# A change to a kernel

A Trainium2 kernel in Tile. Each change is traced through the code before it is run; then its result is given, and at the end why.

## The inputs

From the reference program:

~~~python
D_MODEL = 1024
BATCH = 1
SEQ = 512
DEPTH = 2
GRID_W = 64
CTX_LEN = 256
HEAD_DIM = 64
MIX_WIDTH = D_MODEL
N_GROUPS = 4
GROUP_WIDTH = MIX_WIDTH // N_GROUPS
DIFF_HEADS = GROUP_WIDTH // HEAD_DIM
DIFF_QK_DIM = HEAD_DIM // 2
SWA_HEADS = GROUP_WIDTH // HEAD_DIM
SWA_KV_HEADS = 2
SWA_GROUP = SWA_HEADS // SWA_KV_HEADS
SWA_WINDOW = 128
SWA_BLOCK = 128
NA_HEADS = GROUP_WIDTH // HEAD_DIM
NA_ROWS_MAX = 8
NA_COLS = 16
SCONV_CH = GROUP_WIDTH
SCONV_WIDTH = 3
D_FF = 2816
FFN_CONV_WIDTH = 3
Q_BLOCK = 128
ROPE_THETA = 10000.0
EPS = 1e-6
NEG_INF = -1e30
A_Q = DIFF_HEADS * 2 * DIFF_QK_DIM
A_K = A_Q
A_V = DIFF_HEADS * HEAD_DIM
A_COLS = A_Q + A_K + A_V
B_Q = SWA_HEADS * HEAD_DIM
B_KV = SWA_KV_HEADS * HEAD_DIM
B_COLS = B_Q + 2 * B_KV
C_W = NA_HEADS * HEAD_DIM
C_COLS = 3 * C_W
D_COLS = 3 * SCONV_CH
IN_COLS = A_COLS + B_COLS + C_COLS + D_COLS
kernel_name = "hybrid_parallel_heads_diffusion_trunk"
_drawn_inputs = setup_inputs
def setup_inputs(seed: int = 0) -> dict:
    key = jax.random.key(seed)
    ks = jax.random.split(key, 24)
    f32 = jnp.float32
    nrm = lambda k, shape, s: jax.random.normal(k, shape, f32) * s
    return {
        "x": nrm(ks[0], (BATCH, SEQ, D_MODEL), 1.0),
        "c": nrm(ks[1], (BATCH, D_MODEL), 1.0),
        "ctx": nrm(ks[2], (BATCH, CTX_LEN, D_MODEL), 1.0),
        "c_ctx": nrm(ks[3], (D_MODEL,), 1.0),
        "norm_mix_w": 1.0 + nrm(ks[4], (DEPTH, D_MODEL), 0.01),
        "norm_ffn_w": 1.0 + nrm(ks[5], (DEPTH, D_MODEL), 0.01),
        "w_mod": nrm(ks[6], (DEPTH, D_MODEL, 6 * D_MODEL), 0.5 * D_MODEL ** -0.5),
        "b_mod": nrm(ks[7], (DEPTH, 6 * D_MODEL), 0.02),
        "w_in": nrm(ks[8], (DEPTH, D_MODEL, IN_COLS), D_MODEL ** -0.5),
        "w_out": nrm(ks[9], (DEPTH, MIX_WIDTH, D_MODEL), MIX_WIDTH ** -0.5),
        "diff_lambda_q1": nrm(ks[10], (DEPTH, DIFF_QK_DIM), 0.1),
        "diff_lambda_k1": nrm(ks[11], (DEPTH, DIFF_QK_DIM), 0.1),
        "diff_lambda_q2": nrm(ks[12], (DEPTH, DIFF_QK_DIM), 0.1),
        "diff_lambda_k2": nrm(ks[13], (DEPTH, DIFF_QK_DIM), 0.1),
        "diff_subln_w": 1.0 + nrm(ks[14], (DEPTH, HEAD_DIM), 0.01),
        "swa_sink": nrm(ks[15], (DEPTH, SWA_HEADS), 0.5),
        "na_rpb": nrm(ks[16], (DEPTH, NA_HEADS, 2 * NA_ROWS_MAX - 1, 2 * NA_COLS - 1), 0.02),
        "sconv_w": nrm(ks[17], (DEPTH, SCONV_WIDTH, SCONV_CH), SCONV_WIDTH ** -0.5),
        "ffn_w_up": nrm(ks[18], (DEPTH, D_MODEL, 2 * D_FF), D_MODEL ** -0.5),
        "ffn_conv_w": nrm(ks[19], (DEPTH, FFN_CONV_WIDTH, 2 * D_FF), FFN_CONV_WIDTH ** -0.5),
        "ffn_conv_b": nrm(ks[20], (DEPTH, 2 * D_FF), 0.02),
        "ffn_w_down": nrm(ks[21], (DEPTH, D_FF, D_MODEL), D_FF ** -0.5),
        "final_norm_w": 1.0 + nrm(ks[22], (D_MODEL,), 0.01),
    }
def setup_inputs(seed=0):
    import zlib
    import numpy as np
    out = dict(_drawn_inputs(seed))
    spreads = {}
    factors = {'norm_mix_w': 8.0,
     'norm_ffn_w': 64.0,
     'diff_lambda_q1': 27.044,
     'diff_lambda_k1': 32.45,
     'diff_lambda_q2': 51.648,
     'diff_lambda_k2': 40.168,
     'diff_subln_w': 64.0,
     'swa_sink': 8.0,
     'na_rpb': 64.0,
     'ffn_conv_b': 56.346,
     'final_norm_w': 31.727}
    for name, (base, spread) in spreads.items():
        noise = np.random.default_rng([zlib.crc32(name.encode()), seed]).standard_normal(out[name].shape)
        drawn = base * np.exp(spread * noise) if base else spread * noise
        out[name] = __import__('jax').numpy.asarray(drawn.astype(out[name].dtype))
    for name, factor in factors.items():
        out[name] = (out[name] * factor).astype(out[name].dtype)
    return out
~~~

## The kernel

This version passes the check below. Parts that the changes do not touch are left out, as marked.

~~~python
import math
from contextlib import ExitStack
import numpy as np
import concourse.bass as bass
import concourse.tile as tile
from concourse import mybir
F32 = mybir.dt.float32
F32R = mybir.dt.float32r
AF = mybir.ActivationFunctionType
ALU = mybir.AluOpType
AX = mybir.AxisListType
D = 1024
KT = 8
SEQ = 512
CTX = 256
T = SEQ + CTX
DEPTH = 2
DFF = 2816
NF = DFF // 128
EPS = 1e-6
NEG = -(2.0 ** 100)
BIG = 2.0 ** 64 * (1 - 2.0 ** -23)
FMAX64 = 2.0 ** 122 * (1 - 2.0 ** -18)
CHUNKS = [(0, 8), (8, 15), (15, 22)]
W0 = [0, 8, 24, 32]
CTYPE = [0, 1, 1, 2]
COFF = [16, 8, 0]
O_BMOD, O_NM, O_NF, O_CONV, O_SCONV, O_LAM, O_SUB, O_SINK = 0, 48, 56, 64, 240, 246, 374, 375
NPAR = 379
SEGS = [(0, SEQ), (SEQ, T)]
HALVES = [(0, SEQ // 2), (SEQ // 2, SEQ)]
def f32v(ap):
    return ap.bitcast(F32)
class Trunk:
    def __init__(self, tc, d, ctx):
        self.tc, self.nc, self.d, self.ctx = tc, tc.nc, d, ctx
        self.n = 0
    def pool(self, name, bufs, **kw):
        return self.tc.tile_pool(name=name, bufs=bufs, **kw)
    def build(self):
        nc, tc, d = self.nc, self.tc, self.d
        ctx = self.ctx
# ... lines 43 to 48 stand in the diff
        self.silc = c.tile([128, KT, 32], F32, name="silc")
        self.par = [c.tile([128, NPAR], F32, name=f"par{l}") for l in range(DEPTH)]
        self.fin = c.tile([128, KT], F32, name="fin")
        self.mod = [c.tile([128, 48, 2], F32, name=f"mod{l}") for l in range(DEPTH)]
        self.amix = [c.tile([128, KT, 2], F32, name=f"amix{l}") for l in range(DEPTH)]
        self.affn = [c.tile([128, KT, 2], F32, name=f"affn{l}") for l in range(DEPTH)]
        self.ident = c.tile([128, 128], F32, name="ident")
        self.identr = c.tile([128, 128], F32R, name="identr")
        self.ones = c.tile([128, 128], F32, name="ones")
        self.ones64 = c.tile([128, 128], F32, name="ones64")
        self.maskb = c.tile([128, 384], F32R, name="maskb")
        self.maskc = c.tile([128, 3, 32], F32, name="maskc")
        self.epst = c.tile([128, 1], F32, name="epst")
        self.epst2 = c.tile([128, 1], F32, name="epst2")
        cc = self.sm.tile([128, KT, 2], F32, name="cc")
        nc.sync.dma_start(out=cc, in_=d["cc"])
        nc.vector.memset(self.silc, 0.0)
        nc.scalar.activation(out=self.silc[:, :, 0:2], in_=cc, func=AF.Silu)
        nc.vector.memset(self.ones, 1.0 / D)
# ... lines 68 to 74 stand in the diff
        x = []
        for k in range(KT):
            x.append(self.xp.tile([128, T], F32, tag="x", name="x"))
            nc.sync.dma_start(out=x[k], in_=d["xT"][:, k])
        for l in range(DEPTH):
            nc.sync.dma_start(out=self.par[l], in_=d["par"][l])
        nc.scalar.copy(out=self.identr, in_=self.ident)
        for h in (0, 1, 4, 5, 2, 3, 6, 7):
            self.mod_half(0, h)
        nc.sync.dma_start(out=self.ones64, in_=d["ones64"])
        nc.sync.dma_start(out=self.maskc, in_=d["maskc"])
        nc.sync.dma_start(out=self.fin, in_=d["fin"])
        mb = self.wp.tile([128, 384], F32, tag="raw", bufs=3, name="mb")
        nc.sync.dma_start(out=mb, in_=d["maskb"])
        nc.scalar.copy(out=self.maskb, in_=mb)
# ... lines 90 to 93 left out
        for l in range(DEPTH):
            need = l < DEPTH - 1
            NT = T if need else SEQ
            fes.close()
            with ExitStack() as es:
                self.mixing_pools(es)
                todo = []
                if l == 0:
                    todo = [lambda h=h: self.mod_half(0, h) for h in range(8, 20)]
# ... lines 103 to 105 left out
            segs = SEGS if need else HALVES
# ... lines 107 to 117 left out
            todo = []
            if need:
                todo = [lambda j=j: self.mod_dve(0, j, 2) for j in range(40, 48)]
# ... lines 121 to 125 left out
            def after(sg, l=l, need=need, x=x, y2=y2):
                if need:
# ... lines 128 to 131 left out
                    if sg[1] <= SEQ:
                        for k in range(KT):
                            nc.sync.dma_start(out=xd[:, k, sg[0]:sg[1]], in_=x[k][:, sg[0]:sg[1]])
                else:
                    self.final(x, sg)
            self.ffn(l, x, y, segs, todo, after)
            y = y2
        fes.close()
    def new_y(self):
# ... lines 141 to 157 stand in the diff
        nc = self.nc
        acc = self.ps.tile([128, 512], F32, tag="pj", bufs=2, name="macc")
        for kh in range(2):
            raw = self.wp.tile([128, 4, 256], F32, tag="raw", bufs=3, name="mraw")
            nc.sync.dma_start(out=raw, in_=self.d["wmod"][h, kh])
            for g in range(4):
                nc.tensor.matmul(acc[32 * g:32 * g + 32, 0:256], lhsT=self.silc[:, kh * 4 + g, :], rhs=raw[:, g, :],
                                 start=(kh == 0), stop=(kh == 1), tile_position=(0, 32 * g))
        ev = self.sm.tile([128, 256], F32, tag="mev", bufs=1, name="mev")
        nc.scalar.copy(out=ev, in_=acc[:, 0:256])
# ... lines 168 to 175 left out
    def mod_dve(self, l, j, kinds):
        nc = self.nc
        raw = self.cp.tile([128, D], F32, tag="mrow", bufs=2, name="mrow")
# ... lines 179 to 192 left out
    def rstd_of(self, x, a, b):
# ... lines 194 to 196 left out
        for k in range(KT):
            sq = self.u.tile([128, T], F32, tag="u", name="sq")
# ... lines 199 to 203 left out
        ms = self.ps.tile([128, 1024], F32, tag="sc", bufs=2, name="ms")
# ... lines 205 to 207 left out
        nc.vector.reciprocal(out=r[:, :n], in_=r[:, :n])
        return r
    def norm(self, x, y, sg, A, sh):
        nc = self.nc
        a, b = sg
        n = b - a
        j = 0 if b <= SEQ else 1
        r = self.rstd_of(x, a, b)
        for k in range(KT):
            t = self.u.tile([128, T], F32, tag="u", name="yt")
            yh, yl = y[k]
            nc.vector.scalar_tensor_tensor(out=t[:, :n], in0=x[k][:, a:b], scalar=A[:, k, j:j + 1],
                                           in1=r[:, :n], op0=ALU.mult, op1=ALU.mult)
            nc.scalar.activation(out=yh[:, a:b], in_=t[:, :n], func=AF.Identity, bias=sh[:, k, j:j + 1])
            nc.vector.scalar_tensor_tensor(out=yl[:, a:b], in0=t[:, :n], scalar=sh[:, k, j:j + 1],
                                           in1=f32v(yh[:, a:b]), op0=ALU.add, op1=ALU.subtract)
# ... lines 224 to 233 left out
    def weights(self, src, kk, fast=False):
        nc = self.nc
        raw = self.wp.tile([128, kk, 128], F32, tag="raw", bufs=3, name="raw")
        nc.sync.dma_start(out=raw, in_=src)
        wh = self.wp.tile([128, kk, 128], F32R, tag="wh", bufs=2, name="wh")
        wl = self.wp.tile([128, kk, 128], F32R, tag="wl", bufs=2, name="wl")
        nc.scalar.copy(out=wh, in_=raw)
# ... lines 241 to 244 left out
        wh, wl = w
# ... lines 246 to 251 left out
    def project(self, l, u, y, segs):
        w = self.weights(self.d["win"][l, u], KT)
        out = []
        for a, b in segs:
            p = self.ps.tile([128, 512], F32, tag="pj", bufs=2, name="pj")
            self.product(p[:, :b - a], w, y, a, b)
            out.append((p, a, b))
        if self.todo:
            self.todo.pop(0)()
        return out
    def evac(self, pr, scale=1.0):
        t = self.hl.tile([128, T], F32, tag="hl", name="ev")
        for p, a, b in pr:
            self.nc.scalar.activation(out=t[:, a:b], in_=p[:, :b - a], func=AF.Copy, scale=scale)
        return t
    def rotate(self, t, kind):
        nc = self.nc
        step = 8 if kind == 0 else 16
        mask = [i ^ step for i in range(32)]
        s = self.hl.tile([128, T], F32, tag="hl", name="rot")
        tab = self.wp.tile([128, 2, SEQ], F32, tag="raw", bufs=3, name="rope")
        nc.sync.dma_start(out=tab, in_=self.d["rope"][kind])
        nc.vector.stream_shuffle(out=s[:, :SEQ], in_=t[:, :SEQ], mask=mask)
        nc.gpsimd.tensor_tensor(out=t[:, :SEQ], in0=t[:, :SEQ], in1=tab[:, 0], op=ALU.mult)
        nc.vector.tensor_tensor(out=s[:, :SEQ], in0=s[:, :SEQ], in1=tab[:, 1], op=ALU.mult)
# ... lines 277 to 303 stand in the diff
                src = tp[:, :n * 128].rearrange("p (t j e) -> p t j e", j=2, e=64)
                for dd in range(2):
                    nc.scalar.copy(out=vh[:, i0:i0 + n, :, dd, :], in_=src)
                for dd in range(2):
                    nc.vector.tensor_tensor(out=vl[:, i0:i0 + n, :, dd, :], in0=src,
                                            in1=f32v(vh[:, i0:i0 + n, :, dd, :]), op=ALU.subtract)
            else:
# ... lines 311 to 317 stand in the diff
        nc = self.nc
        nm = self.small("nm")
        nc.vector.tensor_reduce(out=nm, in_=reg, axis=AX.X, op=ALU.max, negate=True)
        if sink is not None:
            nm2 = self.small("nm2")
            nc.vector.scalar_tensor_tensor(out=nm2, in0=sink, scalar=-1.0, in1=nm, op0=ALU.mult, op1=ALU.min)
            nm = nm2
        p = self.pp.tile([128, T], F32, tag="p", name="p")
        s = self.small("sum")
        nc.scalar.activation(out=p[:, :nk], in_=reg, func=AF.Exp, bias=nm, accum_out=s)
        if sink is not None:
            e = self.small("esink")
            nc.scalar.activation(out=e, in_=sink, func=AF.Exp, bias=nm)
            s2 = self.small("sum2")
            nc.vector.tensor_tensor(out=s2, in0=s, in1=e, op=ALU.add)
            s = s2
        r = self.small("rec")
        nc.vector.reciprocal(out=r, in_=s)
        return p, r
    def values(self, ps, vs):
# ... lines 338 to 340 left out
        for k0 in range(0, nkt, 2):
            n = min(2, nkt - k0)
            tp = self.ps.tile([128, 512], F32, tag="tp", bufs=1, name="wtp")
# ... lines 344 to 351 left out
            for i in range(n):
                k = k0 + i
                vh, vl = vs[k]
                sl = slice(i * 256, i * 256 + 256)
                nc.tensor.matmul(o[:, :256], lhsT=vh, rhs=wh[:, sl], start=(k == 0), stop=False)
                nc.tensor.matmul(o[:, :256], lhsT=vh, rhs=wl[:, sl], start=False, stop=False)
                nc.tensor.matmul(o[:, :256], lhsT=vl, rhs=wh[:, sl], start=False, stop=(k == nkt - 1))
        return o
    def scores(self, reg, q, ks, last=True):
        for i, k in enumerate(ks):
            self.nc.tensor.matmul(reg, lhsT=q, rhs=k, start=(i == 0), stop=(last and i == len(ks) - 1))
    def put(self, o, ot, q0, q1):
        nc = self.nc
# ... lines 365 to 387 stand in the diff
        init = 0.8 - 0.6 * math.exp(-0.3 * l)
        e = []
        for i in range(2):
            pr = self.sm.tile([128, 32], F32, tag="lp", bufs=2, name="lp")
            a = par[:, O_LAM + 64 * i:O_LAM + 64 * i + 32]
            b = par[:, O_LAM + 64 * i + 32:O_LAM + 64 * i + 64]
            nc.vector.tensor_tensor(out=pr, in0=a, in1=b, op=ALU.mult)
            s = self.small("ls")
            nc.vector.tensor_reduce(out=s, in_=pr, axis=AX.X, op=ALU.add)
            ex = self.small("lx")
            nc.scalar.activation(out=ex, in_=s, func=AF.Exp)
            e.append(ex)
        self.nlam = self.sm.tile([128, 1], F32, tag="nlam", bufs=1, name="nlam")
        nc.vector.tensor_tensor(out=self.nlam, in0=e[1], in1=e[0], op=ALU.subtract)
# ... lines 402 to 605 stand in the diff
                                            scalar=gate[:, m, (0 if b <= SEQ else 1):(1 if b <= SEQ else 2)],
                                            in1=x[m][:, a:b], op0=ALU.mult, op1=ALU.add)
    def w_out(self, l, s, x, sg):
        a, b = sg
        for m in range(KT):
            w = self.weights(self.d["wout"][l, m], KT, b - a == 256)
            p = self.ps.tile([128, 512], F32, tag="pj", bufs=2, name="po")
            self.product(p[:, :b - a], w, s, a, b)
            self.residual(p, x, self.mod[l][:, 16:24], m, a, b)
    def up(self, l, i, gv, y, psegs, segs, NT):
        nc = self.nc
        w = self.weights(self.d["wup"][l, i, gv], KT)
        p = self.ps.tile([128, 1024], F32, tag="sc", bufs=2, name="pu")
        for a, b in psegs:
            self.product(p[:, a:b], w, y, a, b)
        c0 = O_CONV + 4 * (i + NF * gv)
# ... lines 622 to 630 left out
    def ffn(self, l, x, y, segs, todo, after):
        nc = self.nc
        NT = segs[-1][1]
        cseg = SEGS if NT == T else SEGS[:1]
        gate = self.mod[l][:, 40:48]
        for k0, k1 in CHUNKS:
            G = []
            for i in range(k0, k1):
                pseg = segs if i == 0 else cseg
                ug = self.up(l, i, 0, y, pseg, cseg, NT)
                nc.scalar.activation(out=ug[:, :NT], in_=ug[:, :NT], func=AF.Silu)
                uv = self.up(l, i, 1, y, pseg, cseg, NT)
                nc.gpsimd.tensor_tensor(out=uv[:, :NT], in0=ug[:, :NT], in1=uv[:, :NT], op=ALU.mult)
                gt = self.g.tile([128, 2, T], F32R, tag="g", name="g")
# ... lines 645 to 651 stand in the diff
            for sweep in sweeps:
                for m in range(KT):
                    w = self.weights(self.d["wdn"][l, m, :, k0:k1], k1 - k0, sweep[0][1] - sweep[0][0] == 256)
                    for a, b in sweep:
# ... lines 656 to 665 stand in the diff
    rows, cols = (t // 64).astype(f), (t % 64).astype(f)
    rope = np.zeros((2, 128, 2, SEQ), f)
    for kind, dim in ((0, 32), (1, 64)):
        quarter = dim // 4
        freqs = (f(10000.0) ** (-(np.arange(quarter, dtype=f) / f(quarter)))).astype(f)
        for p in range(128):
# ... lines 672 to 677 left out
    maskb = np.zeros((128, 384), f)
# ... lines 679 to 681 left out
    maskc = np.zeros((128, 3, 32), f)
    c = np.arange(128) % 16
    for ty, i in ((0, 0), (1, 1), (2, 3)):
        cq = 16 * i + c[:, None]
        ck = W0[i] + np.arange(32)[None, :]
        st = np.clip(cq - 8, 0, 48)
        maskc[:, ty] = np.where((ck >= st) & (ck < st + 16), 0.0, NEG)
    ones64 = np.zeros((128, 128), f)
# ... lines 690 to 692 left out
def _layout(i):
    A = {k: np.asarray(v) for k, v in i.items()}
    L = DEPTH
# ... lines 696 to 706 left out
    par = np.zeros((L, 128, NPAR), np.float32)
# ... lines 708 to 741 left out
~~~

## The check

Each version is built for the chip and then run in the instruction-level simulator with its race detector on. The run must end, and the outputs must be finite and agree with the reference within bounds. A version can fail by a data race, a semaphore race, a deadlock, NaN or inf, wrong values, a read of memory that it has not written, or a refusal by the build. The simulator fills memory that was never written with NaN and refuses most reads of bytes that still belong to an earlier tile. Tile gives a tile its slot at its first write; tiles of one tag take their slots in the order in which the code first writes them, while other ready work may be reordered; a deadlock over slots is found when the kernel is built.

## Change 1, to the kernel above

~~~diff
--- before.py
+++ after.py
@@ -43,6 +43,7 @@
         self.const = ctx.enter_context(self.pool("const", 1))
         self.wp = ctx.enter_context(self.pool("wp", 1))
         self.s3 = ctx.enter_context(self.pool("s3", 16))
+        self.os = ctx.enter_context(self.pool("os", 3))
         self.sm = ctx.enter_context(self.pool("sm", 1))
         self.ps = ctx.enter_context(self.pool("ps", 1, space=bass.MemoryType.PSUM))
         c = self.const
@@ -68,7 +69,7 @@
         nc.vector.memset(self.epst, EPS)
         nc.vector.memset(self.epst2, EPS / 64)
         xd = tc.dram_tile([128, KT, T], F32, name="xspill")
-        self.od = tc.dram_tile([128, KT, T], F32, name="ospill")
+        self.od = tc.dram_tile([128, KT, 2, T], F32, name="ospill")
         fes = ExitStack()
         self.ffn_pools(fes)
         nc.sync.dma_start(out=self.ident, in_=d["ident"])
@@ -141,17 +142,17 @@
         return [tuple(self.s3.tile([128, T], F32R, tag="s3", name=n) for n in ("yh", "yl")) for _ in range(KT)]
     def mixing_pools(self, es):
         mk = lambda n, b: es.enter_context(self.pool(n, b, reuse_waits="tile"))
-        self.hl = mk("hl", 8)
-        self.stk = mk("stk", 10)
+        self.hl = mk("hl", 4)
+        self.hl2 = mk("hl2", 2)
+        self.stk = mk("stk", 5)
         self.vp = mk("vp", 4)
         self.wt = mk("wt", 2)
         self.cb = mk("cb", 2)
-        self.os = mk("os", 3)
         self.pp = mk("pp", 5)
     def ffn_pools(self, es):
         mk = lambda n, b: es.enter_context(self.pool(n, b, reuse_waits="tile"))
         self.xp = mk("xp", 8)
-        self.g = mk("g", 9)
+        self.g = mk("g", 8)
         self.cp = mk("cp", 1)
         self.u = mk("u", 6)
     def mod_half(self, l, h):
@@ -277,27 +278,30 @@
         nc.vector.tensor_tensor(out=t[:, :SEQ], in0=t[:, :SEQ], in1=s[:, :SEQ], op=ALU.add)
     def split(self, t, NT):
         nc = self.nc
-        h = self.hl.tile([128, T], F32R, tag="hl", name="hh")
-        lo = self.hl.tile([128, T], F32R, tag="hl", name="ll")
-        nc.scalar.copy(out=h[:, :NT], in_=t[:, :NT])
-        nc.vector.tensor_tensor(out=lo[:, :NT], in0=t[:, :NT], in1=f32v(h[:, :NT]), op=ALU.subtract)
-        return h, lo
+        hl = self.hl2.tile([128, 2, T], F32R, tag="hl2", name="hl2")
+        nc.scalar.copy(out=hl[:, 0, :NT], in_=t[:, :NT])
+        nc.vector.tensor_tensor(out=hl[:, 1, :NT], in0=t[:, :NT], in1=f32v(hl[:, 0, :NT]), op=ALU.subtract)
+        return hl
+    def stash(self, t, NT):
+        hl = self.split(t, NT)
+        self.n += 1
+        scr = self.tc.dram_tile([2, 128, T], F32, name=f"qk{self.n}")
+        self.nc.sync.dma_start(out=scr[:, :, :NT].rearrange("s p t -> p s t"), in_=f32v(hl[:, :, :NT]))
+        return scr
     def stack(self, pieces, NT):
-        s = self.stk.tile([128, T], F32R, tag="stk", name="stk")
+        s = self.stk.tile([128, 2, T], F32R, tag="stk", name="stk")
         o = 0
-        for src, p0, n in pieces:
-            self.nc.sync.dma_start(out=f32v(s[o:o + n, :NT]), in_=f32v(src[p0:p0 + n, :NT]))
+        for src in pieces:
+            n = src.shape[0]
+            self.nc.sync.dma_start(out=f32v(s[o:o + n, :, :NT]), in_=src)
             o += n
         return s
-    def v_tiles(self, t, blocks, dup=False):
+    def v_tiles(self, t, blocks, vh, vl, dup=False):
         nc = self.nc
         nb = len(blocks)
-        shape = [128, nb, 2, 2, 64] if dup else [128, nb, 128]
-        vh = self.vp.tile(shape, F32R, tag="v", name="vh")
-        vl = self.vp.tile(shape, F32R, tag="v", name="vl")
         for i0 in range(0, nb, 4):
             n = min(4, nb - i0)
-            tp = self.ps.tile([128, 512], F32, tag="tp", bufs=1, name="vtp")
+            tp = self.ps.tile([128, 512], F32, tag="pj", bufs=2, name="vtp")
             for i in range(n):
                 nc.tensor.transpose(tp[:, i * 128:i * 128 + 128], blocks[i0 + i], self.ident)
             if dup:
@@ -311,7 +315,6 @@
                 src = tp[:, :n * 128].rearrange("p (t e) -> p t e", e=128)
                 nc.scalar.copy(out=vh[:, i0:i0 + n], in_=src)
                 nc.vector.tensor_tensor(out=vl[:, i0:i0 + n], in0=src, in1=f32v(vh[:, i0:i0 + n]), op=ALU.subtract)
-        return vh, vl
     def small(self, name, w=1):
         return self.sm.tile([128, w], F32, tag="small", bufs=48, name=name)
     def soft(self, reg, nk, sink=None):
@@ -365,23 +368,46 @@
         nc.scalar.copy(out=ot[0:64, q0:q1], in_=o[0:64, 0:128])
         nc.vector.tensor_copy(out=ot[64:128, q0:q1], in_=o[64:128, 128:256])
     def mixing(self, l, y, need, todo):
-        nc = self.nc
-        lat, full = SEGS[:1], SEGS
-        qs = full if need else lat
+        qs = SEGS if need else SEGS[:1]
         NQ = T if need else SEQ
+        self.l, self.y, self.qs, self.NQ, self.todo = l, y, qs, NQ, todo
         self.neg_lambda(l)
-        self.todo = todo
-        for P in range(2):
-            self.keep(P, self.group_a(l, P, y, qs, NQ), NQ)
-        self.group_b(l, y, qs, NQ)
-        for P in range(2):
-            self.keep(4 + P, self.group_c(l, P, y, qs, NQ), NQ)
-        for j in range(2):
-            self.keep(6 + j, self.group_d(l, j, y, qs, NQ), NQ)
+        self.kept = {}
+        def mix(attn, prep, n_attn, n_prep):
+            done = 0
+            for i, _ in enumerate(attn):
+                while done * n_attn < (i + 1) * n_prep and next(prep, 0) != 0:
+                    done += 1
+            for _ in prep:
+                pass
+        def chain(*gens):
+            for g in gens:
+                yield from g
+        nt = NQ // 128
+        A = [GroupA(self, P) for P in range(2)]
+        B = GroupB(self)
+        C = [GroupC(self, P) for P in range(2)]
+        Dg = [GroupD(self, j) for j in range(2)]
+        for _ in A[0].prep():
+            pass
+        A[0].load()
+        mix(A[0].attend(), A[1].prep(), nt, 3)
+        A[1].load()
+        mix(A[1].attend(), B.prep(), nt, 4)
+        B.load()
+        mix(B.attend(), chain(C[0].prep(), C[1].prep()), 2 * nt, 6)
+        C[0].load()
+        mix(C[0].attend(), Dg[0].prep(), nt, 3)
+        C[1].load()
+        mix(C[1].attend(), Dg[1].prep(), nt, 3)
         while self.todo:
             self.todo.pop(0)()
-    def keep(self, k, ot, NQ):
-        self.nc.sync.dma_start(out=self.od[:, k, :NQ], in_=ot[:, :NQ])
+    def keep(self, k, ot):
+        if k >= 5:
+            self.kept[k] = ot
+            return
+        hl = self.split(ot, self.NQ)
+        self.nc.sync.dma_start(out=self.od[:, k, :, :self.NQ], in_=f32v(hl[:, :, :self.NQ]))
     def neg_lambda(self, l):
         nc = self.nc
         par = self.par[l]
@@ -402,204 +428,18 @@
         nc.vector.tensor_scalar(out=self.nlam, in0=self.nlam, scalar1=init, scalar2=None, op0=ALU.subtract)
         self.sublw = self.sm.tile([128, 1], F32, tag="sublw", bufs=1, name="sublw")
         nc.vector.tensor_scalar(out=self.sublw, in0=par[:, O_SUB:O_SUB + 1], scalar1=(1.0 - init) / 8, scalar2=None, op0=ALU.mult)
-    def group_a(self, l, P, y, qs, NQ):
-        nc = self.nc
-        st = []
-        for u, scale, segs in ((P, 32 ** -0.5, qs), (2 + P, 1.0, SEGS)):
-            t = self.evac(self.project(l, u, y, segs), scale)
-            self.rotate(t, 0)
-            NT = segs[-1][1]
-            h, lo = self.split(t, NT)
-            order = (h, h, lo, lo) if u < 2 else (h, lo, h, lo)
-            st.append([self.stack([(s, 32 * g, 32) for s in order], NT) for g in range(4)])
-        qst, kst = st
-        t = self.evac(self.project(l, 4 + P, y, SEGS))
-        vh, vl = self.v_tiles(t, [t[:, i * 128:i * 128 + 128] for i in range(6)])
-        ot = self.os.tile([128, T], F32, tag="o", name="oa")
-        for i in range(NQ // 128):
-            lo, hi = (0, T) if i < 4 else (SEQ, T)
-            nk = hi - lo
-            ws = []
-            for hh in range(2):
-                pr = []
-                for m in range(2):
-                    g = 2 * hh + m
-                    sc = self.ps.tile([128, 1024], F32, tag="sc", bufs=2, name="sca")
-                    q = qst[g][:, i * 128:i * 128 + 128]
-                    for a, b in SEGS:
-                        if a >= lo:
-                            self.scores(sc[:, a:b], q, [kst[g][:, a:b]])
-                    pr.append(self.soft(sc[:, lo:hi], nk))
-                (p1, r1), (p2, r2) = pr
-                c2 = self.small("c2")
-                nc.vector.tensor_tensor(out=c2, in0=r2, in1=self.nlam, op=ALU.mult)
-                nc.gpsimd.tensor_scalar(out=p1[:, :nk], in0=p1[:, :nk], scalar1=r1, scalar2=None, op0=ALU.mult)
-                nc.vector.scalar_tensor_tensor(out=p1[:, :nk], in0=p2[:, :nk], scalar=c2, in1=p1[:, :nk],
-                                               op0=ALU.mult, op1=ALU.add)
-                ws.append(p1)
-            kt0 = lo // 128
-            ov = self.values(ws, [(vh[:, k, :], vl[:, k, :]) for k in range(kt0, 6)])
-            self.put(ov, ot, i * 128, i * 128 + 128)
-        sq = self.hl.tile([128, T], F32, tag="hl", name="asq")
-        nc.vector.tensor_scalar(out=sq[:, :NQ], in0=ot[:, :NQ], scalar1=BIG, scalar2=-BIG, op0=ALU.min, op1=ALU.max)
-        nc.scalar.activation(out=sq[:, :NQ], in_=sq[:, :NQ], func=AF.Square)
-        ms = self.ps.tile([128, 1024], F32, tag="sc", bufs=2, name="ams")
-        for a, b in SEGS:
-            if a < NQ:
-                nc.tensor.matmul(ms[:, a:b], lhsT=self.ones64, rhs=sq[:, a:b], start=True, stop=True)
-        nc.vector.tensor_scalar(out=sq[:, :NQ], in0=ms[:, :NQ], scalar1=2.0 ** 122, scalar2=None, op0=ALU.min)
-        r = self.hl.tile([128, T], F32, tag="hl", name="arstd")
-        nc.scalar.activation(out=r[:, :NQ], in_=sq[:, :NQ], func=AF.Sqrt, scale=1.0 / 64, bias=self.epst2)
-        nc.vector.reciprocal(out=r[:, :NQ], in_=r[:, :NQ])
-        nc.vector.scalar_tensor_tensor(out=r[:, :NQ], in0=sq[:, :NQ], scalar=FMAX64, in1=r[:, :NQ],
-                                       op0=ALU.is_lt, op1=ALU.mult)
-        nc.vector.scalar_tensor_tensor(out=ot[:, :NQ], in0=ot[:, :NQ], scalar=self.sublw, in1=r[:, :NQ],
-                                       op0=ALU.mult, op1=ALU.mult)
-        return ot
-    def qk64(self, l, u, y, segs, scale, kind):
-        t = self.evac(self.project(l, u, y, segs), scale)
-        if kind is not None:
-            self.rotate(t, kind)
-        return self.split(t, segs[-1][1])
-    def group_b(self, l, y, qs, NQ):
-        nc = self.nc
-        h, lo = self.qk64(l, 8, y, SEGS, 1.0, 1)
-        kst = [[self.stack([(s, 64 * j, 64), (s, 64 * j, 64)], T) for s in (h, lo)] for j in range(2)]
-        t = self.evac(self.project(l, 9, y, SEGS))
-        vh, vl = self.v_tiles(t, [t[:, i * 128:i * 128 + 128] for i in range(6)], dup=True)
-        vs = lambda j, k: (vh[:, k, j].rearrange("p d e -> p (d e)"), vl[:, k, j].rearrange("p d e -> p (d e)"))
-        for j in range(2):
-            h, lo = self.qk64(l, 6 + j, y, qs, 0.125, 1)
-            qst = [self.stack([(h, 64 * g, 64), (lo, 64 * g, 64)], NQ) for g in range(2)]
-            ot = self.os.tile([128, T], F32, tag="o", name="ob")
-            for i in range(NQ // 128):
-                if i < 4:
-                    b0, b1 = max(i - 1, 0), min(i + 1, 3)
-                    nl = (b1 - b0 + 1) * 128
-                    kts = [4, 5] + list(range(b0, b1 + 1))
-                else:
-                    nl, kts = 0, [4, 5]
-                nk = CTX + nl
-                ws = []
-                for g in range(2):
-                    sc = self.ps.tile([128, 1024], F32, tag="sc", bufs=2, name="scb")
-                    q = qst[g][:, i * 128:i * 128 + 128]
-                    self.scores(sc[:, 256:512], q, [kst[j][0][:, SEQ:T], kst[j][1][:, SEQ:T]])
-                    if nl:
-                        reg = sc[:, 512:512 + nl]
-                        sl = slice(b0 * 128, b0 * 128 + nl)
-                        self.scores(reg, q, [kst[j][0][:, sl], kst[j][1][:, sl]], last=False)
-                        m0 = 128 * (b0 - (i - 1))
-                        nc.tensor.matmul(reg, lhsT=self.identr, rhs=self.maskb[:, m0:m0 + nl], start=False, stop=True)
-                    hd = 2 * j + g
-                    p, r = self.soft(sc[:, 256:256 + nk], nk, self.par[l][:, O_SINK + hd:O_SINK + hd + 1])
-                    nc.vector.tensor_scalar(out=p[:, :nk], in0=p[:, :nk], scalar1=r, scalar2=None, op0=ALU.mult)
-                    ws.append(p)
-                ov = self.values(ws, [vs(j, k) for k in kts])
-                self.put(ov, ot, i * 128, i * 128 + 128)
-            self.keep(2 + j, ot, NQ)
-    def bias_c(self, raw, ty):
-        nc = self.nc
-        f = self.cb.tile([128, 8, 32], F32, tag="bf", bufs=1, name="bf")
-        for r in range(8):
-            nc.gpsimd.tensor_tensor(out=f[:, r], in0=raw[:, r, COFF[ty]:COFF[ty] + 32],
-                                    in1=self.maskc[:, ty], op=ALU.add)
-        bh = self.cb.tile([128, 8, 32], F32R, tag="bh", bufs=3, name="bh")
-        bl = self.cb.tile([128, 8, 32], F32R, tag="bl", bufs=3, name="bl")
-        nc.scalar.copy(out=bh, in_=f)
-        nc.gpsimd.tensor_tensor(out=bl, in0=f, in1=f32v(bh), op=ALU.subtract)
-        return bh, bl
-    def group_c(self, l, P, y, qs, NQ):
-        nc = self.nc
-        t = self.hl.tile([128, T], F32, tag="hl", name="qc")
-        for p, a, b in self.project(l, 10 + P, y, qs):
-            if a == 0:
-                nc.scalar.activation(out=t[:, :SEQ].rearrange("p (i r c) -> p r i c", i=4, r=8),
-                                     in_=p.rearrange("p (r i c) -> p r i c", r=8, i=4), func=AF.Copy, scale=0.125)
-            else:
-                nc.scalar.activation(out=t[:, a:b], in_=p[:, :b - a], func=AF.Copy, scale=0.125)
-        h, lo = self.split(t, NQ)
-        qst = [self.stack([(h, 64 * g, 64), (lo, 64 * g, 64)], NQ) for g in range(2)]
-        h, lo = self.qk64(l, 12 + P, y, SEGS, 1.0, None)
-        kst = [[self.stack([(s, 64 * j, 64), (s, 64 * j, 64)], T) for s in (h, lo)] for j in range(2)]
-        wins = [self.hl.tile([128, T], F32, tag="hl", name="vw") for _ in range(2)]
-        (pl, _, _), (pc, _, _) = self.project(l, 14 + P, y, SEGS)
-        grid = pl.rearrange("p (r c) -> p r c", c=64)
-        nc.scalar.copy(out=wins[0][:, SEQ:T], in_=pc[:, :CTX])
-        for i in range(4):
-            dst = wins[i // 2][:, (i % 2) * 256:(i % 2) * 256 + 256].rearrange("p (r u) -> p r u", u=32)
-            (nc.scalar.copy if i % 2 else nc.vector.tensor_copy)(out=dst, in_=grid[:, :, W0[i]:W0[i] + 32])
-        blocks = [wins[0][:, SEQ + 128 * b:SEQ + 128 * b + 128] for b in range(2)]
-        for i in range(4):
-            for b in range(2):
-                c0 = (i % 2) * 256 + b * 128
-                blocks.append(wins[i // 2][:, c0:c0 + 128])
-        vh, vl = self.v_tiles(t, blocks)
-        rpb = []
-        for g in range(2):
-            raw = self.cb.tile([128, 8, 48], F32, tag="rpb", name="rpb")
-            nc.sync.dma_start(out=raw, in_=self.d["rpb"][l, 2 * P + g])
-            rpb.append(raw)
-        ot = self.os.tile([128, T], F32, tag="o", name="oc")
-        ogrid = ot[:, :SEQ].rearrange("p (r c) -> p r c", c=64)
-        for i in range(NQ // 128):
-            ws = []
-            if i in (0, 1, 3):
-                bias = [self.bias_c(rpb[g], CTYPE[i]) for g in range(2)]
-            for g in range(2):
-                sc = self.ps.tile([128, 1024], F32, tag="sc", bufs=2, name="scc")
-                q = qst[g][:, i * 128:i * 128 + 128]
-                self.scores(sc[:, 0:256], q, [kst[g][0][:, SEQ:T], kst[g][1][:, SEQ:T]])
-                nk = 256
-                if i < 4:
-                    nk = 512
-                    w = [kst[g][s][:, :SEQ].rearrange("p (r c) -> p r c", c=64)[:, :, W0[i]:W0[i] + 32] for s in range(2)]
-                    self.scores(sc[:, 256:512], q, w, last=False)
-                    for s in range(2):
-                        nc.tensor.matmul(sc[:, 256:512], lhsT=self.identr,
-                                         rhs=bias[g][s].rearrange("p r u -> p (r u)"),
-                                         start=False, stop=(s == 1))
-                p, r = self.soft(sc[:, :nk], nk)
-                nc.vector.tensor_scalar(out=p[:, :nk], in0=p[:, :nk], scalar1=r, scalar2=None, op0=ALU.mult)
-                ws.append(p)
-            kts = [0, 1] + ([2 + 2 * i, 3 + 2 * i] if i < 4 else [])
-            ov = self.values(ws, [(vh[:, k, :], vl[:, k, :]) for k in kts])
-            if i < 4:
-                src = ov[:, :256].rearrange("p (h r c) -> p h r c", h=2, r=8)
-                nc.scalar.copy(out=ogrid[0:64, :, 16 * i:16 * i + 16], in_=src[0:64, 0])
-                nc.vector.tensor_copy(out=ogrid[64:128, :, 16 * i:16 * i + 16], in_=src[64:128, 1])
-            else:
-                self.put(ov, ot, i * 128, i * 128 + 128)
-        return ot
-    def group_d(self, l, j, y, qs, NQ):
-        nc = self.nc
-        w = self.par[l][:, O_SCONV + 3 * j:O_SCONV + 3 * j + 3]
-        cg = self.evac(self.project(l, 18 + j, y, qs))
-        z = self.hl.tile([128, T], F32, tag="hl", name="z")
-        for p, a, b in self.project(l, 20 + j, y, qs):
-            nc.vector.tensor_tensor(out=z[:, a:b], in0=p[:, :b - a], in1=cg[:, a:b], op=ALU.mult)
-        cv = self.hl.tile([128, T], F32, tag="hl", name="cv")
-        nc.scalar.activation(out=cv[:, :NQ], in_=z[:, :NQ], func=AF.Copy, scale=w[:, 1:2])
-        for a, b in qs:
-            nc.vector.scalar_tensor_tensor(out=cv[:, a + 1:b], in0=z[:, a:b - 1], scalar=w[:, 0:1],
-                                           in1=cv[:, a + 1:b], op0=ALU.mult, op1=ALU.add)
-            nc.vector.scalar_tensor_tensor(out=cv[:, a:b - 1], in0=z[:, a + 1:b], scalar=w[:, 2:3],
-                                           in1=cv[:, a:b - 1], op0=ALU.mult, op1=ALU.add)
-        ot = self.os.tile([128, T], F32, tag="o", name="od")
-        for p, a, b in self.project(l, 16 + j, y, qs):
-            nc.vector.tensor_tensor(out=ot[:, a:b], in0=p[:, :b - a], in1=cv[:, a:b], op=ALU.mult)
-        return ot
     def load_o(self, NT):
         nc = self.nc
         s = []
         for k in range(KT):
-            o = self.u.tile([128, T], F32, tag="u", name="o")
-            nc.sync.dma_start(out=o[:, :NT], in_=self.od[:, k, :NT])
             g = self.g.tile([128, 2, T], F32R, tag="g", name="og")
-            h, lo = g[:, 0], g[:, 1]
-            nc.scalar.copy(out=h[:, :NT], in_=o[:, :NT])
-            nc.vector.tensor_tensor(out=lo[:, :NT], in0=o[:, :NT], in1=f32v(h[:, :NT]), op=ALU.subtract)
-            s.append((h, lo))
+            if k in self.kept:
+                o = self.kept[k]
+                nc.scalar.copy(out=g[:, 0, :NT], in_=o[:, :NT])
+                nc.vector.tensor_tensor(out=g[:, 1, :NT], in0=o[:, :NT], in1=f32v(g[:, 0, :NT]), op=ALU.subtract)
+            else:
+                nc.sync.dma_start(out=f32v(g[:, :, :NT]), in_=self.od[:, k, :, :NT])
+            s.append((g[:, 0], g[:, 1]))
         return s
     def residual(self, p, x, gate, m, a, b):
         self.nc.vector.scalar_tensor_tensor(out=x[m][:, a:b], in0=p[:, :b - a],
@@ -645,7 +485,7 @@
                 nc.scalar.copy(out=gt[:, 0, :NT], in_=uv[:, :NT])
                 nc.vector.tensor_tensor(out=gt[:, 1, :NT], in0=uv[:, :NT], in1=f32v(gt[:, 0, :NT]), op=ALU.subtract)
                 G.append((gt[:, 0], gt[:, 1]))
-                for _ in range(3 if k0 == 0 else 2):
+                for _ in range(2):
                     if todo:
                         todo.pop(0)()
             sweeps = [[sg] for sg in segs] if k1 == NF else [cseg]
@@ -656,10 +496,258 @@
                         p = self.ps.tile([128, 512], F32, tag="pj", bufs=2, name="pd")
                         self.product(p[:, :b - a], w, G, a, b)
                         self.residual(p, x, gate, m, a, b)
-                    if todo:
+                    if todo and m % 2:
                         todo.pop(0)()
                 if k1 == NF:
                     after(sweep[0])
+class Group:
+    def __init__(self, K):
+        self.K, self.nc, self.l, self.y, self.qs, self.NQ = K, K.nc, K.l, K.y, K.qs, K.NQ
+    def out_tile(self, name):
+        return self.K.os.tile([128, T], F32, tag="o", name=name)
+    def qk(self, u, segs, scale, kind=None):
+        K = self.K
+        t = K.evac(K.project(self.l, u, self.y, segs), scale)
+        if kind is not None:
+            K.rotate(t, kind)
+        return K.stash(t, segs[-1][1])
+    def q64(self, scr):
+        return self.K.stack([scr[s, :, :self.NQ].rearrange("(g d) t -> d g t", d=64) for s in range(2)], self.NQ)
+    def k64(self, scr, j):
+        src = scr[:, 64 * j:64 * j + 64].rearrange("s d t -> d s t")
+        return self.K.stack([src, src], T)
+class GroupA(Group):
+    def __init__(self, K, P):
+        super().__init__(K)
+        self.P = P
+    def prep(self):
+        K, P = self.K, self.P
+        self.qscr = self.qk(P, self.qs, 32 ** -0.5, 0)
+        yield 1
+        self.kscr = self.qk(2 + P, SEGS, 1.0, 0)
+        yield 1
+        t = K.evac(K.project(self.l, 4 + P, self.y, SEGS))
+        v = K.vp.tile([128, 2, 6, 128], F32R, tag="v", name="va")
+        K.v_tiles(t, [t[:, i * 128:i * 128 + 128] for i in range(6)], v[:, 0], v[:, 1])
+        self.v = v
+        yield 1
+    def load(self):
+        self.st = []
+        for scr, parts, NT in ((self.qscr, (0, 0, 1, 1), self.NQ), (self.kscr, (0, 1, 0, 1), T)):
+            self.st.append([self.K.stack([scr[s, 64 * hh:64 * hh + 64, :NT].rearrange("(m d) t -> d m t", d=32)
+                                          for s in parts], NT) for hh in range(2)])
+    def attend(self):
+        K, nc, v = self.K, self.nc, self.v
+        qst, kst = self.st
+        NQ = self.NQ
+        ot = self.out_tile("oa")
+        for i in range(NQ // 128):
+            lo, hi = (0, T) if i < 4 else (SEQ, T)
+            nk = hi - lo
+            ws = []
+            for hh in range(2):
+                pr = []
+                for m in range(2):
+                    sc = K.ps.tile([128, 1024], F32, tag="sc", bufs=2, name="sca")
+                    q = qst[hh][:, m, i * 128:i * 128 + 128]
+                    for a, b in SEGS:
+                        if a >= lo:
+                            K.scores(sc[:, a:b], q, [kst[hh][:, m, a:b]])
+                    pr.append(K.soft(sc[:, lo:hi], nk))
+                (p1, r1), (p2, r2) = pr
+                c2 = K.small("c2")
+                nc.vector.tensor_tensor(out=c2, in0=r2, in1=K.nlam, op=ALU.mult)
+                nc.scalar.activation(out=p1[:, :nk], in_=p1[:, :nk], func=AF.Copy, scale=r1)
+                nc.vector.scalar_tensor_tensor(out=p1[:, :nk], in0=p2[:, :nk], scalar=c2, in1=p1[:, :nk],
+                                               op0=ALU.mult, op1=ALU.add)
+                ws.append(p1)
+            ov = K.values(ws, [(v[:, 0, k], v[:, 1, k]) for k in range(lo // 128, 6)])
+            K.put(ov, ot, i * 128, i * 128 + 128)
+            if i == NQ // 128 - 1:
+                self.norm(ot)
+                K.keep(self.P, ot)
+            yield 1
+    def norm(self, ot):
+        K, nc, NQ = self.K, self.nc, self.NQ
+        sq = K.pp.tile([128, T], F32, tag="p", name="asq")
+        nc.vector.tensor_scalar(out=sq[:, :NQ], in0=ot[:, :NQ], scalar1=BIG, scalar2=-BIG, op0=ALU.min, op1=ALU.max)
+        nc.scalar.activation(out=sq[:, :NQ], in_=sq[:, :NQ], func=AF.Square)
+        ms = K.ps.tile([128, 1024], F32, tag="sc", bufs=2, name="ams")
+        for a, b in self.qs:
+            nc.tensor.matmul(ms[:, a:b], lhsT=K.ones64, rhs=sq[:, a:b], start=True, stop=True)
+        nc.vector.tensor_scalar(out=sq[:, :NQ], in0=ms[:, :NQ], scalar1=2.0 ** 122, scalar2=None, op0=ALU.min)
+        r = K.pp.tile([128, T], F32, tag="p", name="arstd")
+        nc.scalar.activation(out=r[:, :NQ], in_=sq[:, :NQ], func=AF.Sqrt, scale=1.0 / 64, bias=K.epst2)
+        nc.vector.reciprocal(out=r[:, :NQ], in_=r[:, :NQ])
+        nc.vector.scalar_tensor_tensor(out=r[:, :NQ], in0=sq[:, :NQ], scalar=FMAX64, in1=r[:, :NQ],
+                                       op0=ALU.is_lt, op1=ALU.mult)
+        nc.vector.scalar_tensor_tensor(out=ot[:, :NQ], in0=ot[:, :NQ], scalar=K.sublw, in1=r[:, :NQ],
+                                       op0=ALU.mult, op1=ALU.mult)
+class GroupB(Group):
+    def prep(self):
+        K = self.K
+        self.kscr = self.qk(8, SEGS, 1.0, 1)
+        yield 1
+        t = K.evac(K.project(self.l, 9, self.y, SEGS))
+        self.v = [K.vp.tile([128, 6, 2, 2, 64], F32R, tag="v", name="vb") for _ in range(2)]
+        K.v_tiles(t, [t[:, i * 128:i * 128 + 128] for i in range(6)], *self.v, dup=True)
+        yield 1
+        self.qscr = []
+        for j in range(2):
+            self.qscr.append(self.qk(6 + j, self.qs, 0.125, 1))
+            yield 1
+    def load(self):
+        self.kst, self.qst = [None] * 2, [None] * 2
+        for j in range(2):
+            self.kst[j] = self.k64(self.kscr, j)
+            self.qst[j] = self.q64(self.qscr[j])
+    def attend(self):
+        K, nc, l, NQ = self.K, self.nc, self.l, self.NQ
+        vh, vl = self.v
+        for j in range(2):
+            kst, qst = self.kst[j], self.qst[j]
+            ot = self.out_tile("ob")
+            for i in range(NQ // 128):
+                if i < 4:
+                    b0, b1 = max(i - 1, 0), min(i + 1, 3)
+                    nl = (b1 - b0 + 1) * 128
+                    kts = [4, 5] + list(range(b0, b1 + 1))
+                else:
+                    nl, kts = 0, [4, 5]
+                nk = CTX + nl
+                ws = []
+                for g in range(2):
+                    sc = K.ps.tile([128, 1024], F32, tag="sc", bufs=2, name="scb")
+                    q = qst[:, g, i * 128:i * 128 + 128]
+                    K.scores(sc[:, 256:512], q, [kst[:, s, SEQ:T] for s in range(2)])
+                    if nl:
+                        reg = sc[:, 512:512 + nl]
+                        sl = slice(b0 * 128, b0 * 128 + nl)
+                        K.scores(reg, q, [kst[:, s, sl] for s in range(2)], last=False)
+                        m0 = 128 * (b0 - (i - 1))
+                        nc.tensor.matmul(reg, lhsT=K.identr, rhs=K.maskb[:, m0:m0 + nl], start=False, stop=True)
+                    hd = 2 * j + g
+                    p, r = K.soft(sc[:, 256:256 + nk], nk, K.par[l][:, O_SINK + hd:O_SINK + hd + 1])
+                    nc.vector.tensor_scalar(out=p[:, :nk], in0=p[:, :nk], scalar1=r, scalar2=None, op0=ALU.mult)
+                    ws.append(p)
+                vs = [tuple(x[:, k, j].rearrange("p d e -> p (d e)") for x in (vh, vl)) for k in kts]
+                K.put(K.values(ws, vs), ot, i * 128, i * 128 + 128)
+                if i == NQ // 128 - 1:
+                    K.keep(2 + j, ot)
+                yield 1
+class GroupC(Group):
+    def __init__(self, K, P):
+        super().__init__(K)
+        self.P = P
+    def prep(self):
+        K, nc, P, l, y = self.K, self.nc, self.P, self.l, self.y
+        pr = K.project(l, 10 + P, y, self.qs)
+        t = K.hl.tile([128, T], F32, tag="hl", name="qc")
+        for p, a, b in pr:
+            if a == 0:
+                nc.scalar.activation(out=t[:, :SEQ].rearrange("p (i r c) -> p r i c", i=4, r=8),
+                                     in_=p.rearrange("p (r i c) -> p r i c", r=8, i=4), func=AF.Copy, scale=0.125)
+            else:
+                nc.scalar.activation(out=t[:, a:b], in_=p[:, :b - a], func=AF.Copy, scale=0.125)
+        self.qscr = K.stash(t, self.NQ)
+        yield 1
+        self.kscr = self.qk(12 + P, SEGS, 1.0)
+        yield 1
+        (pl, _, _), (pc, _, _) = K.project(l, 14 + P, y, SEGS)
+        wins = [K.hl.tile([128, T], F32, tag="hl", name="vw") for _ in range(2)]
+        grid = pl.rearrange("p (r c) -> p r c", c=64)
+        nc.scalar.copy(out=wins[0][:, SEQ:T], in_=pc[:, :CTX])
+        blocks = [wins[0][:, SEQ + 128 * b:SEQ + 128 * b + 128] for b in range(2)]
+        for i in range(4):
+            dst = wins[i // 2][:, (i % 2) * 256:(i % 2) * 256 + 256]
+            (nc.scalar.copy if i % 2 else nc.vector.tensor_copy)(
+                out=dst.rearrange("p (r u) -> p r u", u=32), in_=grid[:, :, W0[i]:W0[i] + 32])
+            blocks += [dst[:, 0:128], dst[:, 128:256]]
+        self.v = [K.vp.tile([128, 10, 128], F32R, tag="v", name="vc") for _ in range(2)]
+        K.v_tiles(None, blocks, *self.v)
+        yield 1
+    def load(self):
+        K, nc = self.K, self.nc
+        self.qst = self.q64(self.qscr)
+        self.kst = [self.k64(self.kscr, g) for g in range(2)]
+        self.rpb = []
+        for g in range(2):
+            raw = K.cb.tile([128, 8, 48], F32, tag="rpb", name="rpb")
+            nc.sync.dma_start(out=raw, in_=K.d["rpb"][self.l, 2 * self.P + g])
+            self.rpb.append(raw)
+    def bias(self, raw, ty):
+        K, nc = self.K, self.nc
+        f = K.cb.tile([128, 8, 32], F32, tag="bf", bufs=1, name="bf")
+        for r in range(8):
+            nc.gpsimd.tensor_tensor(out=f[:, r], in0=raw[:, r, COFF[ty]:COFF[ty] + 32],
+                                    in1=K.maskc[:, ty], op=ALU.add)
+        bh = K.cb.tile([128, 8, 32], F32R, tag="bh", bufs=3, name="bh")
+        bl = K.cb.tile([128, 8, 32], F32R, tag="bl", bufs=3, name="bl")
+        nc.scalar.copy(out=bh, in_=f)
+        nc.gpsimd.tensor_tensor(out=bl, in0=f, in1=f32v(bh), op=ALU.subtract)
+        return bh, bl
+    def attend(self):
+        K, nc, NQ = self.K, self.nc, self.NQ
+        vh, vl = self.v
+        ot = self.out_tile("oc")
+        ogrid = ot[:, :SEQ].rearrange("p (r c) -> p r c", c=64)
+        for i in range(NQ // 128):
+            ws = []
+            if i in (0, 1, 3):
+                bias = [self.bias(self.rpb[g], CTYPE[i]) for g in range(2)]
+            for g in range(2):
+                sc = K.ps.tile([128, 1024], F32, tag="sc", bufs=2, name="scc")
+                q = self.qst[:, g, i * 128:i * 128 + 128]
+                kst = self.kst[g]
+                K.scores(sc[:, 0:256], q, [kst[:, s, SEQ:T] for s in range(2)])
+                nk = 256
+                if i < 4:
+                    nk = 512
+                    K.scores(sc[:, 256:512], q,
+                             [kst[:, s, :SEQ].rearrange("p (r c) -> p r c", c=64)[:, :, W0[i]:W0[i] + 32]
+                              for s in range(2)], last=False)
+                    for s in range(2):
+                        nc.tensor.matmul(sc[:, 256:512], lhsT=K.identr, rhs=bias[g][s].rearrange("p r u -> p (r u)"),
+                                         start=False, stop=(s == 1))
+                p, r = K.soft(sc[:, :nk], nk)
+                nc.vector.tensor_scalar(out=p[:, :nk], in0=p[:, :nk], scalar1=r, scalar2=None, op0=ALU.mult)
+                ws.append(p)
+            kts = [0, 1] + ([2 + 2 * i, 3 + 2 * i] if i < 4 else [])
+            ov = K.values(ws, [(vh[:, k], vl[:, k]) for k in kts])
+            if i < 4:
+                src = ov[:, :256].rearrange("p (h r c) -> p h r c", h=2, r=8)
+                nc.scalar.copy(out=ogrid[0:64, :, 16 * i:16 * i + 16], in_=src[0:64, 0])
+                nc.vector.tensor_copy(out=ogrid[64:128, :, 16 * i:16 * i + 16], in_=src[64:128, 1])
+            else:
+                K.put(ov, ot, i * 128, i * 128 + 128)
+            if i == NQ // 128 - 1:
+                K.keep(4 + self.P, ot)
+            yield 1
+class GroupD(Group):
+    def __init__(self, K, j):
+        super().__init__(K)
+        self.j = j
+    def prep(self):
+        K, nc, l, j, y, qs, NQ = self.K, self.nc, self.l, self.j, self.y, self.qs, self.NQ
+        w = K.par[l][:, O_SCONV + 3 * j:O_SCONV + 3 * j + 3]
+        cg = K.evac(K.project(l, 18 + j, y, qs))
+        yield 1
+        z = K.hl.tile([128, T], F32, tag="hl", name="z")
+        for p, a, b in K.project(l, 20 + j, y, qs):
+            nc.vector.tensor_tensor(out=z[:, a:b], in0=p[:, :b - a], in1=cg[:, a:b], op=ALU.mult)
+        cv = K.hl.tile([128, T], F32, tag="hl", name="cv")
+        nc.scalar.activation(out=cv[:, :NQ], in_=z[:, :NQ], func=AF.Copy, scale=w[:, 1:2])
+        for a, b in qs:
+            nc.vector.scalar_tensor_tensor(out=cv[:, a + 1:b], in0=z[:, a:b - 1], scalar=w[:, 0:1],
+                                           in1=cv[:, a + 1:b], op0=ALU.mult, op1=ALU.add)
+            nc.vector.scalar_tensor_tensor(out=cv[:, a:b - 1], in0=z[:, a + 1:b], scalar=w[:, 2:3],
+                                           in1=cv[:, a:b - 1], op0=ALU.mult, op1=ALU.add)
+        yield 1
+        ot = self.out_tile("od")
+        for p, a, b in K.project(l, 16 + j, y, qs):
+            nc.vector.tensor_tensor(out=ot[:, a:b], in0=p[:, :b - a], in1=cv[:, a:b], op=ALU.mult)
+        K.keep(6 + j, ot)
+        yield 1
 def _tables():
     f = np.float32
     t = np.arange(SEQ)
~~~

### Trace

1. The hunks, in order.
 - `build`: pool `os` (3 slots) becomes a whole-kernel pool.
 - `ospill`: gains an axis of 2.
 - Pools: `hl` 8 to 4, new `hl2` 2, `stk` 10 to 5, `g` 9 to 8.
 - `split`, `stash`, `stack`: the h/lo pair becomes one `[128, 2, T]` tile, and repartitioning goes through new DRAM tiles `qk{n}`.
 - `v_tiles`: takes its outputs from the caller, and its PSUM tag moves from `tp` to `pj`.
 - `mixing`, `keep`: generators interleave attention with the next group's preparation, and k >= 5 stays in SBUF.
 - Old groups removed; `load_o` reads `od` or `kept`.
 - `ffn`: fewer `todo` pops.
 - New classes GroupA to GroupD.

2. Space. `hl` drops 4*3072 = 12288 B and `hl2` adds 2*6144 = 12288. `stk` goes from 10*3072 to 5*6144, which is equal. `vp` still has a largest tile of 6144 B and 4 slots. Mixing therefore does not grow. In the FFN phase `os` adds 9216 and `g` frees 6144, so growth is 3072 B. Visible tiles there: const about 9184, `wp` 28672, `s3` 49152, `os` 9216, `sm` about 2900, `xp` 24576, `g` 49152, `mrow` 8192, `u` 18432, about 199500 in all. The Trainium skill's SBUF page gives about 208 KiB usable (212992). Left-out tiles (such as parts of `mod_dve`) must fit in roughly 13 KB. The total cannot be completed, and the visible part leaves room.

3. Does the scratch carry the right bytes? `stash` writes `scr[:, :, :NT].rearrange("s p t -> p s t")` from `hl[:, :, :NT]`, so scr[s, p, t] = part s. The old A group used partition 32*g with g = 2*hh+m and orders (h,h,lo,lo) and (h,lo,h,lo). The new `scr[s, 64*hh:64*hh+64, :NT].rearrange("(m d) t -> d m t", d=32)` picks row 64*hh+32*m+d, with parts (0,0,1,1) and (0,1,0,1). For hh=1, m=1 the row is 96+d, as before. Source shape is [32, 2, NT] and destination `s[o:o+n, :, :NT]` has o = 0, 32, 64, 96. They match.

4. `q64`: "(g d) t -> d g t" gives rows 64*g+d, h in partitions 0-63 and lo in 64-127, as the old `stack([(h, 64*g, 64), (lo, 64*g, 64)])`. `k64`: [64, 2, T] twice, so `kst[:, s]` is part s duplicated in both halves, as the old kst[j][s]. Lengths: q scratch is written to `segs[-1][1]`, which is T or SEQ, equal to NQ; C's is stashed with `self.NQ`; k scratches use SEGS, hence all of T. No unwritten column is read. The DRAM-side step over rows is allowed, since only the SBUF side must take partitions from dim 0, and here it does. The scratches are Tile's DRAM tiles with a tracked write before the read, the mechanism of `xspill`.

5. `mix` by hand. A0 with nt=6, n_prep=3: i=0 gives done=1; i=1 tests 6<6, no; i=2 gives 2; i=4 gives 3. `A[1].load()` follows, after every scratch is written. With nt=4: i=0, 1 and 2 run the three. B.prep has 4 yields, chain(C0, C1) 6, D 3, all matching the counts given. The tail `for _ in prep` finishes any generator.

6. Can `v` slots lock? In order the tiles are va0, va1, vb, vb, vc0 x2, vc1 x2, with 4 slots. vc0 takes the va slots, free after A1. vc1 is prepared at `done`=6: for 12 attention steps, i=10 tests 60<66 and runs it, while step i=11 of B still reads vb. With 8 steps, i=6 tests 40<42 and leaves i=7. So in code order vc1's first write precedes the last read of the tiles whose slots it needs. Tile may run other ready work while that write waits. What does the blocked preparation hold? Two `vtp` tiles in `pj`, at most two `vw` tiles in `hl`.

7. What does B's last step need? `sc`, `p`, `small`, `wt`, the `values` output bank, `wtp` on tag `tp`, then `hl2` for `keep(3)`. None of these is `pj` or `hl`. Since `vtp` now uses `pj` instead of `tp`, `wtp` is not queued behind it. B finishes, vb is released, vc1 proceeds. With the old tag this would have been a cycle; as written it closes.

8. `pj` otherwise: `project` fills two tiles, then `self.todo.pop(0)()` may write `macc` on the same tag before `evac` in code order. `evac` needs only `p` and an `hl` slot, so it runs and frees a bank. For `hl` with 4 slots, the tiles of one preparation include D's cg, z and cv, or A's t and rot. C allocates `qc` after its project, and `vw` likewise. Next owners wait on readers that are already in code.

9. `o` slots: oa0, oa1, ob0, ob1, oc0, od0, oc1, od1. `od0` is written while oc0 is being filled; both fit because ob0 is gone. At oc1, od0 is kept and oc0 is released by `keep(4)`. od1 takes that last slot. Three kept tiles (k = 5, 6, 7) fill exactly three slots until `load_o` reads them, and the next layer's oa0 comes after that in code. `os` lives in `ctx`, so closing the mixing pools does not touch them. This closes.

10. `stk` needs 4 for A, 4 for B, 3 for C, against 5 slots; each load comes after the previous group's attention was issued, so waits are on earlier code only. `pp` with 5: four softmax tiles per A step, then `asq` and `arstd` after the reads. `rpb` has 2 slots and 2 tiles per load.

11. Operands. A's `activation(... func=AF.Copy, scale=r1)` takes a [128,1] pointer scale in place, and D already uses Copy with `w[:, 1:2]`. A's `v[:, 0, k]` is [128,128]. B's `vh[:, k, j]` flattens d,e to 128. C's ten blocks keep their order: two context, then `dst[:, 0:128]`, `dst[:, 128:256]` per window, matching `2 + 2*i`. `norm` loops over `self.qs`, the same columns as `if a < NQ`. `ms` is read over those columns only.

12. `od`: `keep` writes `[:, k, :, :NQ]` for k = 0..4, and `load_o` reads exactly those k, `kept` covering 5, 6, 7. C0 keeps 4, C1 keeps 5. The `g` tile receives both parts by DMA as f32 bytes of already rounded values. With 8 `g` slots, `load_o` uses 8 and the largest chunk has 8.

13. Are fewer `todo` pops enough? At l=0 the first visible entries are j = 40..47, the FFN gate. Chunk 0 pops 2*8 = 16 before the first `residual`, so these are done. Up to the first `after`: 16+4+14+4+14+4 = 56. The rest of the list is in left-out lines 121 to 125; 8 plus 48 columns of the next layer would be exactly 56, but this cannot be confirmed.

14. Weighing. The riskiest new access is vc1's first write before B's last read of vb; it closes because `name="vtp"` now sits on tag `pj`, which B's attention never needs. Scratch layouts and slot counts agree. What remains is unseen: the full `todo` list and the FFN space margin. The forecast is that the version passes.

Verdict before the run: it passes the check (chance of passing: 77 in 100).

### Result

The version passed the check.

## Why change 1 passed

A near version deadlocked:

~~~text
DeadlockException: Deadlock detected!
Tile vtp_3738 (needed by I-3739, InstMatmult from kernel.py::306) is waiting for a slot of tag 'tp' of pool 'ps' (bufs=1); all of that tag's slots are held by vtp_3731.
Tile vc_3729 (needed by I-3736, InstTensorCopy from kernel.py::316) is waiting for a slot of tag 'v' of pool 'vp' (bufs=4); all of that tag's slots are held by vb_1956, vb_1957, vc_3096, vc_3097.
Tile stk_4423 (needed by I-4424, InstDMACopy from kernel.py::296) is waiting for a slot of tag 'stk' (without tag= or offset=, a tile's tag is its name) of pool 'stk' (bufs=5); all of that tag's slots are held by stk_3806, stk_3809, stk_3812, stk_4417, stk_4420.
[cut]
~~~

From that version to this one:

~~~diff
--- before.py
+++ after.py
@@ -302,5 +302,5 @@
         for i0 in range(0, nb, 4):
             n = min(4, nb - i0)
-            tp = self.ps.tile([128, 512], F32, tag="tp", bufs=1, name="vtp")
+            tp = self.ps.tile([128, 512], F32, tag="pj", bufs=2, name="vtp")
             for i in range(n):
                 nc.tensor.transpose(tp[:, i * 128:i * 128 + 128], blocks[i0 + i], self.ident)
@@ -570,5 +570,5 @@
     def norm(self, ot):
         K, nc, NQ = self.K, self.nc, self.NQ
-        sq = K.hl.tile([128, T], F32, tag="hl", name="asq")
+        sq = K.pp.tile([128, T], F32, tag="p", name="asq")
         nc.vector.tensor_scalar(out=sq[:, :NQ], in0=ot[:, :NQ], scalar1=BIG, scalar2=-BIG, op0=ALU.min, op1=ALU.max)
         nc.scalar.activation(out=sq[:, :NQ], in_=sq[:, :NQ], func=AF.Square)
@@ -577,5 +577,5 @@
             nc.tensor.matmul(ms[:, a:b], lhsT=K.ones64, rhs=sq[:, a:b], start=True, stop=True)
         nc.vector.tensor_scalar(out=sq[:, :NQ], in0=ms[:, :NQ], scalar1=2.0 ** 122, scalar2=None, op0=ALU.min)
-        r = K.hl.tile([128, T], F32, tag="hl", name="arstd")
+        r = K.pp.tile([128, T], F32, tag="p", name="arstd")
         nc.scalar.activation(out=r[:, :NQ], in_=sq[:, :NQ], func=AF.Sqrt, scale=1.0 / 64, bias=K.epst2)
         nc.vector.reciprocal(out=r[:, :NQ], in_=r[:, :NQ])
~~~

The place that could most easily have broken is the interleaving of B's attention with the preparation of C's second group. With `K.vp` holding 4 slots, `self.v = [K.vp.tile([128, 10, 128]` for that group must wait for the `vb` tiles. In code order its first write precedes B's last step, which still reads `vb` and must write `wtp` on tag `tp`, with `bufs=1`.

The line that keeps this right is `tp = self.ps.tile([128, 512], F32, tag="pj", bufs=2, name="vtp")`: stalled transposes hold `pj`, so `wtp` stays free, B finishes, and `vb` is released.

The near version had `vtp` on `tp`. Its message shows `vc_3729` waiting for tag `v`, held by `vb_1956`, `vb_1957`, `vc_3096` and `vc_3097`, and `vtp_3738` waiting for `tp`, held by `vtp_3731`. That held tile is emptied by copies into the waiting `vc` tile (likely I-3736), and B's `wtp` queues behind it. The `stk_4423` wait is likely a consequence: C's load stands behind stalled C work.

The rule comes from the code and the check's statement: a tag's tiles take slots in the order written. The uncut part of the message names neither `asq` nor `arstd`, nor `wtp`, whose place in the queue is read from the code.

On a chip. No chip run of this version is shown, and a pass in the simulator leaves that open.

The trace in hindsight. The forecast was right, and by the real cause: steps 6 and 7 found the stalled `vc` write and named the old tag as a cycle, which the near version's run confirms. The recounts agree: preparation 6 runs at i=10 (60<66) of 12 and i=6 (40<42) of 8; 4, 4 and 3 `stk` tiles; 56 `todo` pops; 3072 B of FFN growth.

Step 7 rested on a left-out line, the tag of the `values` output `o`. Step 9 assumed where the left-out code calls `load_o`, and steps 2 and 13 left space and the `todo` list open. The pass settles these for the build and the simulator.

To carry over. When generators interleave one group's preparation with another's attention, check for each preparation tile that waits on the attention's slots whether what it holds meanwhile, PSUM tags included, is needed by the attention steps still to come.
